# Attention softmax: moving the sink logit's placement from VectorE to ScalarE and folding it into the row maximum differently

A Trainium2 kernel in raw Bass, reviewed for correctness before it was run.

## The reference

~~~python
import jax, jax.numpy as jnp
from jax import lax
import numpy as np
D_MODEL = 2048
BATCH = 1
SEQ = 512
DEPTH = 2
GRID_W = 64
CTX_LEN = 256
HEAD_DIM = 128
N_Q_HEADS = 12
N_KV_HEADS = 4
GQA_GROUP = N_Q_HEADS // N_KV_HEADS
WINDOW = 128
BLOCK = WINDOW
ATTN_WIDTH = N_Q_HEADS * HEAD_DIM
KV_WIDTH = N_KV_HEADS * HEAD_DIM
FOURIER_WIDTH = D_MODEL - ATTN_WIDTH
FOURIER_GROUPS = 4
FOURIER_GROUP_DIM = FOURIER_WIDTH // FOURIER_GROUPS
MIX0_WIDTH = ATTN_WIDTH + FOURIER_WIDTH
SPLIT0 = (ATTN_WIDTH, ATTN_WIDTH + KV_WIDTH, ATTN_WIDTH + 2 * KV_WIDTH,
          ATTN_WIDTH + 2 * KV_WIDTH + FOURIER_WIDTH)
IN0_WIDTH = ATTN_WIDTH + 2 * KV_WIDTH + FOURIER_WIDTH + MIX0_WIDTH
POOL_WINDOWS = (2, 4, 8, 16)
POOL_GROUPS = len(POOL_WINDOWS)
POOL_WIDTH = D_MODEL
POOL_GROUP_DIM = POOL_WIDTH // POOL_GROUPS
IN1_WIDTH = 2 * POOL_WIDTH
ROPE_BASE = 10000.0
ROPE_PAIRS_PER_AXIS = HEAD_DIM // 4
RMS_EPS = 1e-6
kernel_name = "hybrid_swa_fourier_pool_prefix_dit"
def rmsnorm(x, g):
    xf = x.astype(jnp.float32)
    y = xf * lax.rsqrt(jnp.mean(xf * xf, axis=-1, keepdims=True) + RMS_EPS)
    return (y * g.astype(jnp.float32)).astype(x.dtype)
def adaln(cond, w_mod, b_mod):
    m = jax.nn.silu(cond) @ w_mod + b_mod
    return jnp.split(m, 3, axis=-1)
def axial_rope(rows):
    row = jnp.repeat(jnp.arange(rows, dtype=jnp.float32), GRID_W)
    col = jnp.tile(jnp.arange(GRID_W, dtype=jnp.float32), rows)
    inv = 1.0 / (ROPE_BASE ** (jnp.arange(ROPE_PAIRS_PER_AXIS, dtype=jnp.float32) / ROPE_PAIRS_PER_AXIS))
    ang = jnp.stack([row[:, None] * inv, col[:, None] * inv], axis=1)
    return jnp.cos(ang), jnp.sin(ang)
def apply_rope(x, cos, sin):
    B, S, H, _ = x.shape
    xr = x.reshape(B, S, H, 2, 2, ROPE_PAIRS_PER_AXIS).astype(jnp.float32)
    x1, x2 = xr[..., 0, :], xr[..., 1, :]
    cs, sn = cos[None, :, None], sin[None, :, None]
    out = jnp.stack([x1 * cs - x2 * sn, x2 * cs + x1 * sn], axis=-2)
    return out.reshape(B, S, H, HEAD_DIM).astype(x.dtype)
def sink_logits(sink, lead_shape):
    s = sink.astype(jnp.float32).reshape(1, N_KV_HEADS, GQA_GROUP, 1, 1)
    return jnp.broadcast_to(s, lead_shape + (1,))
def windowed_attention(q, k, v, k_ctx, v_ctx, sink):
    B, S = q.shape[:2]
    C = k_ctx.shape[1]
    nblk = S // BLOCK
    scale = HEAD_DIM ** -0.5
    pad = ((0, 0), (WINDOW, WINDOW), (0, 0), (0, 0))
    kp = jnp.pad(k, pad)
    vp = jnp.pad(v, pad)
    qb = q.reshape(B, nblk, BLOCK, N_KV_HEADS, GQA_GROUP, HEAD_DIM).transpose(1, 0, 2, 3, 4, 5)
    def attend_block(args):
        n, qn = args
        kw = lax.dynamic_slice_in_dim(kp, n * BLOCK, BLOCK + 2 * WINDOW, axis=1)
        vw = lax.dynamic_slice_in_dim(vp, n * BLOCK, BLOCK + 2 * WINDOW, axis=1)
        s_win = jnp.einsum('bqkgd,bjkd->bkgqj', qn, kw).astype(jnp.float32) * scale
        s_ctx = jnp.einsum('bqkgd,bjkd->bkgqj', qn, k_ctx).astype(jnp.float32) * scale
        kpos = n * BLOCK - WINDOW + jnp.arange(BLOCK + 2 * WINDOW)
        qpos = n * BLOCK + jnp.arange(BLOCK)
        valid = (jnp.abs(kpos[None, :] - qpos[:, None]) <= WINDOW) & (kpos >= 0)[None, :] & (kpos < S)[None, :]
        s_win = jnp.where(valid, s_win, -jnp.inf)
        logits = jnp.concatenate([sink_logits(sink, s_win.shape[:-1]), s_ctx, s_win], axis=-1)
        p = jax.nn.softmax(logits, axis=-1)
        p_ctx = p[..., 1:1 + C].astype(v.dtype)
        p_win = p[..., 1 + C:].astype(v.dtype)
        return (jnp.einsum('bkgqj,bjkd->bqkgd', p_ctx, v_ctx)
                + jnp.einsum('bkgqj,bjkd->bqkgd', p_win, vw))
    out = lax.map(attend_block, (jnp.arange(nblk), qb))
    return out.transpose(1, 0, 2, 3, 4, 5).reshape(B, S, ATTN_WIDTH)
def context_attention(q, k, v, sink):
    B, C = q.shape[:2]
    qg = q.reshape(B, C, N_KV_HEADS, GQA_GROUP, HEAD_DIM)
    s = jnp.einsum('bqkgd,bjkd->bkgqj', qg, k).astype(jnp.float32) * (HEAD_DIM ** -0.5)
    logits = jnp.concatenate([sink_logits(sink, s.shape[:-1]), s], axis=-1)
    p = jax.nn.softmax(logits, axis=-1)[..., 1:].astype(v.dtype)
    return jnp.einsum('bkgqj,bjkd->bqkgd', p, v).reshape(B, C, ATTN_WIDTH)
def fourier_mix(f, w_f):
    B, N, _ = f.shape
    fg = f.reshape(B, N, FOURIER_GROUPS, FOURIER_GROUP_DIM).astype(jnp.float32)
    z = jnp.fft.fft2(fg, axes=(1, 3), norm="ortho").real.astype(f.dtype)
    return jnp.einsum('bngc,gcd->bngd', z, w_f).reshape(B, N, FOURIER_WIDTH)
def multiscale_pool(u, w_grp, layer_scale):
    B, N, _ = u.shape
    ug = u.reshape(B, N, POOL_GROUPS, POOL_GROUP_DIM)
    cs = jnp.concatenate([jnp.zeros((B, 1, POOL_GROUPS, POOL_GROUP_DIM), jnp.float32),
                          jnp.cumsum(ug.astype(jnp.float32), axis=1)], axis=1)
    t = jnp.arange(N)[:, None]
    w = jnp.array(POOL_WINDOWS, dtype=jnp.int32)[None, :]
    lo = jnp.clip(t - w // 2, 0, N)
    hi = jnp.clip(t - w // 2 + w, 0, N)
    gidx = jnp.arange(POOL_GROUPS)[None, :]
    win_sum = cs[:, hi, gidx, :] - cs[:, lo, gidx, :]
    mean = win_sum / (hi - lo).astype(jnp.float32)[None, :, :, None]
    pooled = (mean - ug.astype(jnp.float32)).astype(u.dtype)
    y = jnp.einsum('bngc,gcd->bngd', pooled, w_grp).reshape(B, N, POOL_WIDTH)
    return y * layer_scale
def attn_fourier_layer(x, ctx, c, c_ctx, cos, sin, norm_g, w_mod, b_mod, w_in, sink, w_f, w_out, need_ctx_out):
    B, S, _ = x.shape
    C = ctx.shape[1]
    shift, scale, gate = adaln(c, w_mod, b_mod)
    shift_c, scale_c, gate_c = adaln(c_ctx, w_mod, b_mod)
    h = rmsnorm(x, norm_g) * (1.0 + scale[:, None]) + shift[:, None]
    hc = rmsnorm(ctx, norm_g) * (1.0 + scale_c) + shift_c
    q, k, v, f, z = jnp.split(h @ w_in, SPLIT0, axis=-1)
    q = apply_rope(q.reshape(B, S, N_Q_HEADS, HEAD_DIM), cos, sin)
    k = apply_rope(k.reshape(B, S, N_KV_HEADS, HEAD_DIM), cos, sin)
    v = v.reshape(B, S, N_KV_HEADS, HEAD_DIM)
    if need_ctx_out:
        qc, kc, vc, fc, zc = jnp.split(hc @ w_in, SPLIT0, axis=-1)
    else:
        kc, vc = jnp.split(hc @ w_in[:, ATTN_WIDTH:ATTN_WIDTH + 2 * KV_WIDTH], 2, axis=-1)
    kc = kc.reshape(B, C, N_KV_HEADS, HEAD_DIM)
    vc = vc.reshape(B, C, N_KV_HEADS, HEAD_DIM)
    y = jnp.concatenate([windowed_attention(q, k, v, kc, vc, sink), fourier_mix(f, w_f)], axis=-1)
    x = x + gate[:, None] * ((y * jax.nn.silu(z)) @ w_out)
    if need_ctx_out:
        qc = qc.reshape(B, C, N_Q_HEADS, HEAD_DIM)
        yc = jnp.concatenate([context_attention(qc, kc, vc, sink), fourier_mix(fc, w_f)], axis=-1)
        ctx = ctx + gate_c * ((yc * jax.nn.silu(zc)) @ w_out)
    return x, ctx
def pool_branch(h, w_in, w_grp, layer_scale, w_out):
    u, z = jnp.split(h @ w_in, 2, axis=-1)
    return (multiscale_pool(u, w_grp, layer_scale) * jax.nn.silu(z)) @ w_out
def pool_layer(x, ctx, c, c_ctx, norm_g, w_mod, b_mod, w_in, w_grp, layer_scale, w_out, need_ctx_out):
    shift, scale, gate = adaln(c, w_mod, b_mod)
    h = rmsnorm(x, norm_g) * (1.0 + scale[:, None]) + shift[:, None]
    x = x + gate[:, None] * pool_branch(h, w_in, w_grp, layer_scale, w_out)
    if need_ctx_out:
        shift_c, scale_c, gate_c = adaln(c_ctx, w_mod, b_mod)
        hc = rmsnorm(ctx, norm_g) * (1.0 + scale_c) + shift_c
        ctx = ctx + gate_c * pool_branch(hc, w_in, w_grp, layer_scale, w_out)
    return x, ctx
def setup_inputs(seed: int = 0) -> dict:
    key = jax.random.key(seed)
    ks = jax.random.split(key, 20)
    D = D_MODEL
    nrm = jax.random.normal
    f32 = jnp.float32
    return {
        "x": nrm(ks[0], (BATCH, SEQ, D), f32),
        "c": nrm(ks[1], (BATCH, D), f32),
        "ctx": nrm(ks[2], (BATCH, CTX_LEN, D), f32),
        "c_ctx": nrm(ks[3], (D,), f32),
        "l0_norm": 1.0 + 0.1 * nrm(ks[4], (D,), f32),
        "l0_w_mod": nrm(ks[5], (D, 3 * D), f32) * (0.5 * D ** -0.5),
        "l0_b_mod": 0.02 * nrm(ks[6], (3 * D,), f32),
        "l0_w_in": nrm(ks[7], (D, IN0_WIDTH), f32) * D ** -0.5,
        "l0_sink": nrm(ks[8], (N_Q_HEADS,), f32),
        "l0_w_f": nrm(ks[9], (FOURIER_GROUPS, FOURIER_GROUP_DIM, FOURIER_GROUP_DIM), f32) * FOURIER_GROUP_DIM ** -0.5,
        "l0_w_out": nrm(ks[10], (MIX0_WIDTH, D), f32) * MIX0_WIDTH ** -0.5,
        "l1_norm": 1.0 + 0.1 * nrm(ks[11], (D,), f32),
        "l1_w_mod": nrm(ks[12], (D, 3 * D), f32) * (0.5 * D ** -0.5),
        "l1_b_mod": 0.02 * nrm(ks[13], (3 * D,), f32),
        "l1_w_in": nrm(ks[14], (D, IN1_WIDTH), f32) * D ** -0.5,
        "l1_w_grp": nrm(ks[15], (POOL_GROUPS, POOL_GROUP_DIM, POOL_GROUP_DIM), f32) * POOL_GROUP_DIM ** -0.5,
        "l1_scale": 1.0 + 0.1 * nrm(ks[16], (POOL_WIDTH,), f32),
        "l1_w_out": nrm(ks[17], (POOL_WIDTH, D), f32) * POOL_WIDTH ** -0.5,
        "final_norm": 1.0 + 0.1 * nrm(ks[18], (D,), f32),
    }
def reference(x, c, ctx, c_ctx,
              l0_norm, l0_w_mod, l0_b_mod, l0_w_in, l0_sink, l0_w_f, l0_w_out,
              l1_norm, l1_w_mod, l1_b_mod, l1_w_in, l1_w_grp, l1_scale, l1_w_out,
              final_norm):
    ROWS = x.shape[1] // GRID_W
    cos, sin = axial_rope(ROWS)
    layer_params = [
        (l0_norm, l0_w_mod, l0_b_mod, l0_w_in, l0_sink, l0_w_f, l0_w_out),
        (l1_norm, l1_w_mod, l1_b_mod, l1_w_in, l1_w_grp, l1_scale, l1_w_out),
    ]
    for i in range(DEPTH):
        need_ctx_out = any(j % 2 == 0 for j in range(i + 1, DEPTH))
        if i % 2 == 0:
            x, ctx = attn_fourier_layer(x, ctx, c, c_ctx, cos, sin, *layer_params[i], need_ctx_out)
        else:
            x, ctx = pool_layer(x, ctx, c, c_ctx, *layer_params[i], need_ctx_out)
    return rmsnorm(x, final_norm)
_drawn_inputs = setup_inputs
def setup_inputs(seed=0):
    import zlib
    import numpy as np
    out = dict(_drawn_inputs(seed))
    spreads = {}
    factors = {'ctx': 4.68,
     'l0_norm': 4.558,
     'l0_b_mod': 7.149,
     'l0_sink': 8.0,
     'l1_b_mod': 4.23,
     'l1_scale': 15.145,
     'l1_norm': 3.361}
    for name, (base, spread) in spreads.items():
        noise = np.random.default_rng([zlib.crc32(name.encode()), seed]).standard_normal(out[name].shape)
        drawn = base * np.exp(spread * noise) if base else spread * noise
        out[name] = __import__('jax').numpy.asarray(drawn.astype(out[name].dtype))
    for name, factor in factors.items():
        out[name] = (out[name] * factor).astype(out[name].dtype)
    return out
~~~

## The kernel before

This version passed the check below.

Parts that the change does not touch are left out, as marked.

~~~python
from contextlib import ExitStack
import numpy as np
import concourse.bass as bass
from concourse import mybir
P = 128
D = 2048
SEQ = 512
CTX = 256
KT = D // P
GROUP = 4
QUADRANT = P // 4
COLS = GROUP * P
HALVES = KT // 2
HEADS, KV_HEADS = 12, 4
GQA = HEADS // KV_HEADS
BLOCKS = SEQ // P
CTX_TILES = CTX // P
STEPS = BLOCKS * GQA
FG = 4
POOL_WINDOWS = (16, 8, 4, 2)
PAD = 8
WIDE = SEQ + 2 * PAD
SCALE = float(P) ** -0.5
EPS = 1e-6
MASKED = -1.0e30
RAW_SLOTS = 4
# ... lines 27 to 29 left out
PAIRS = KT // 2
BATCHES = PAIRS * GROUP
BATCH_SLOTS = 4
RAW_LANDINGS = len(range(0, BATCHES, BATCH_SLOTS))
assert RAW_LANDINGS == len(range(1, BATCHES, BATCH_SLOTS))
B_K, B_V, B_F, B_Q, B_Z, B_O, B_U, B_Z1, B_O1 = starts(1, 1, 1, 3, 4, 4, 4, 4)
LOWER, UPPER = (0, 1, 2, 3), (4, 5, 6, 7)
BANKS = ([LOWER, (6, 7, 4, 5), (2, 3, 0, 1), UPPER, LOWER, UPPER] + [LOWER] * 4 + [UPPER, LOWER] * 8)
POOL_BANKS = (UPPER, LOWER, UPPER, LOWER)
M_Z, M_O, M_U, M_O1, M_END = starts(7, 2, 4, 1, 2)[1:]
EARLY_JOBS = [(2,) * 7 + (0,), (2,) * 7 + (0,), (2,) + (1,) * 7, (2,) + (1,) * 7, (2, 2) + (1,) * 6]
# ... lines 41 to 43 left out
EARLY = KT - GROUP
SQ_X, SQ_C, SQ_0, SQ_1 = starts(KT, PAIRS, KT)
SUM_0, SUM_1, SUM_END = starts(2 + KT, 2 + KT - GROUP)
PIECES, PIECES_BEFORE = 8, 3
V_C, V_BM0, V_BMB, V_G0, V_G1, V_GF, V_LS, V_SINK, V_END = starts(
    2 * KT, 4 * KT, 4 * KT, KT, KT, KT, KT, HEADS)
ALU = mybir.AluOpType
ACT = mybir.ActivationFunctionType
AX = mybir.AxisListType
# ... lines 53 to 68 left out
def block_tiles(n):
    return max(n - 1, 0), min(n + 2, BLOCKS)
def score_width(k):
    first, end = block_tiles(k // GQA)
    return (end - first) * P + CTX + 1
UNIT_SLOTS = (2, 4, 6, 7, 9, 10, 13)
QUERY_SLOTS = (2, 5, 8)
TILE_SLOTS = (2, 4, 6, 7, 9, 11)
JOB_SLOTS = (1, 3, 5, 8, 9, 11, 12)
BANK_STEPS = (3, 2, 2, 2, 3, 2, 2, 3, 2, 2, 3, 2, 2, 2)
assert sum(BANK_STEPS) == GROUP * HALVES
BLOCK_SLOTS = (4, 7, 10, 13)
LATE_POOL_TILES = (0, 1, 2, 3)
MIXER_SLOT, FFT_SLOT = 5, 1
# ... lines 83 to 90 left out
KEY_STEPS = opening_steps(3, (2, 1, 1, 0, 0, 1, 1, 1, 1) + (0, 2) * 10, 0, GROUP * HALVES)
CONTEXT_STEPS = opening_steps(7, (4, 0, 0, 0, 2) + (0, 2) * 10, 0, GROUP * HALVES)
SUM_X_STEP, SUM_C_STEP = 1, 5
AWAKE_STEP, AWAKE_PRODUCTS = 3, 5
CONTEXT_SLOTS = 4
BY_TILES = 2
SPLIT_ORDER = [(p, v) for p in range(PAIRS) for v in range(2)]
def split_at(p, v):
    return 2 * SPLIT_ORDER.index((p, v))
MASK_TILES = 3 + CTX_TILES + 1
BIAS_BANKS = (0, 4)
HALF = SEQ // 2
EVEN_TILES, ODD_TILES = 3, 2
EVEN_COLS, ODD_COLS = HALF + 1, HALF - 1
TURN_COLS = EVEN_TILES * EVEN_COLS + ODD_TILES * ODD_COLS
def build(nc, mod0, weights, modb, cond_in, xT, ctxT, vectors, wf, ident_in, masks_in, rope_in, dft_tok_in,
          dft_ch_in, edges_in, outT):
    with ExitStack() as whole:
        def sb(name, shape, dt, scope=whole):
            return scope.enter_context(nc.sbuf_tensor(name, shape, dt))
        def sem(name):
            return whole.enter_context(nc.semaphore(name))
# ... lines 113 to 176 left out
        probs_cols = 5 * P + 1
        probs = [kv_part(k_rope, [probs_cols]), tmp[:].rearrange("p a n -> p (a n)")[:, 0:probs_cols]]
        ident = kv_part(k_rope + 5 * P + 2, [P])
        key_raw = kv_part(k_rope, [2, COLS])
# ... lines 181 to 187 left out
        ps = whole.enter_context(nc.psum_tensor("ps", [P, 8, 512], F32))
        ps_flat = ps[:].rearrange("p b n -> p (b n)")
        ROW_BANKS, TOK_BANK, ROOT_BANKS = (6, 7), 4, (5, 6)
# ... lines 191 to 201 left out
        def turned_tiles(k, dst):
            tiles, j = score_width(k) // P, k % GQA
            return (dst[:, 0:tiles, j * P:(j + 1) * P],
                    ps_flat[:, 6 * 512:6 * 512 + tiles * P].rearrange("p (t q) -> p t q", q=P))
        S_END = 6 * 512 - 256
        raw_landed = [sem(f"raw_landed{i}") for i in range(RAW_SLOTS)]
        chunk_landed = [sem(f"chunk_landed{i}") for i in range(2)]
        batch_landed = [sem(f"batch_landed{i}") for i in range(4)]
        first_key_landed, key_landed = sem("first_key_landed"), sem("key_landed")
        x_landed = [sem(f"x_landed{i}") for i in range(4)]
        res_landed = sem("res_landed")
        ctx_landed, vec_landed, rope_landed = sem("ctx_landed"), sem("vec_landed"), sem("rope_landed")
        fft_landed, attn_landed, stored = sem("fft_landed"), sem("attn_landed"), sem("stored")
        ones_ready, own = sem("ones_ready"), sem("own")
        cond_tanh, cond_ready = sem("cond_tanh"), sem("cond_ready")
        mod_used, mod0_ready, tokens_summed = sem("mod_used"), sem("mod0_ready"), sem("tokens_summed")
        sink_placed, masking_begun = sem("sink_placed"), sem("masking_begun")
        acc_step, modv_ready = sem("acc_step"), sem("modv_ready")
        cond_row_landed, cond_row_tanh = sem("cond_row_landed"), sem("cond_row_tanh")
        cond_row_ready = sem("cond_row_ready")
        squared, sq_summed, sq_added = sem("squared"), sem("sq_summed"), sem("sq_added")
        ctx_added, ctx_root_ready = sem("ctx_added"), sem("ctx_root_ready")
        ctx_root_spread, ctx_eye_landed = sem("ctx_root_spread"), sem("ctx_eye_landed")
        ssum_hi_ready, ssum_lo_ready = sem("ssum_hi_ready"), sem("ssum_lo_ready")
        ssum_done, var_ready, rstd_ready = sem("ssum_done"), sem("var_ready"), sem("rstd_ready")
        hi_ready, lo_ready, weights_used = sem("hi_ready"), sem("lo_ready"), sem("weights_used")
        tile_ready, split_hi, split_done = sem("tile_ready"), sem("split_hi"), sem("split_done")
        bank_done, bank_free = sem("bank_done"), sem("bank_free")
        cbank_done, cbank_free = sem("cbank_done"), sem("cbank_free")
        roped = sem("roped")
        mixer_done, mixer_ready = sem("mixer_done"), sem("mixer_ready")
        ft_done, ft_ready, fft_done, fft_free = sem("ft_done"), sem("ft_ready"), sem("fft_done"), sem("fft_free")
# ... lines 234 to 320 left out
        def _(act):
            def hi(n, j, grp=0, free=True):
# ... lines 323 to 331 left out
                elif free and j <= HALVES:
                    act.wait_ge(weights_used, (n - grp) * (HALVES - 1) + (j - 1))
                nc.scalar.copy(w_hi[:, j % 2], src).then_inc(hi_ready, 1)
            def square(t):
                if t >= 3:
# ... lines 337 to 355 left out
            def group(n, b, evac=None, ctx_banks=None, side=None, grp=0, begun=False):
# ... lines 357 to 361 left out
                if evac:
                    for m in range(GROUP):
                        act.wait_ge(bank_done, b * GROUP + m + 1)
                        nc.scalar.copy(evac(m), ps[:, BANKS[b][m]]).then_inc(bank_free, 1)
                else:
                    act.wait_ge(bank_done, (b + 1) * GROUP)
                if ctx_banks:
                    act.wait_ge(cbank_done, ctx_banks)
                hi(n, HALVES + 1)
            act.dma_start(vec[:], vectors).then_inc(vec_landed, 16)
            act.wait_ge(vec_landed, 16)
            nc.scalar.activation(cond_t[:].rearrange("p t v -> p (t v)"), vec[:, V_C:V_BM0], ACT.Tanh,
# ... lines 374 to 392 left out
            split_pair(0, 1)
            nc.scalar.copy(rstd_c, ps[:, 5, 0:CTX]).then_inc(rstd_ready, 1)
            hi(G_K, 1, free=False)
            split_pair(1, 0)
# ... lines 397 to 431 left out
            def keys_and_first_queries(i):
                piece(k_hi[:, 0:SEQ], keys[:, i])
                piece(k_hi[:, SEQ:], keys_c[:, i])
                piece(q_hi[:, 0], main[:, bass.ds(i * GQA + FG, GQA), 0:P])
            for m in range(GROUP):
                act.wait_ge(bank_done, m + 1)
                nc.scalar.copy(keys[:, m], ps[:, BANKS[B_K][m]]).then_inc(bank_free, 1)
            act.wait_ge(cbank_done, GROUP)
            hi(G_K, HALVES + 1)
# ... lines 441 to 444 left out
            def copy_mixers(s):
                if s == MIXER_SLOT:
                    for g in range(FG):
                        act.wait_ge(mixer_done, 2 * (g // 2) + 2)
                        nc.scalar.copy(mixer[:, g], ps[:, 4 + g // 2, (g % 2) * 2 * P:(g % 2 + 1) * 2 * P]
                                       ).then_inc(mixer_ready, 1)
            group(G_F, B_F, lambda m: main[:, m], side=copy_mixers)
            def fourier_beside(s):
                g, f = s - FFT_SLOT, s - FFT_SLOT - 1
                if 0 <= g < FG:
                    act.wait_ge(ft_done, g + 1)
                    if g >= 2:
                        act.wait_ge(fft_done, g - 1)
                    nc.scalar.copy(half_ft[:, g % 2].rearrange("p t n -> p (t n)"),
                                   ps_flat[:, 0:(EVEN_TILES + ODD_TILES) * P]).then_inc(ft_ready, 1)
                if 0 <= f < FG:
# ... lines 461 to 463 left out
                    out = ps[:, 2 + f % 2]
                    nc.scalar.copy(main[:, f, 0:HALF + 1:HALF], out[:, 0:HALF + 1:HALF])
                    nc.scalar.copy(tmp[:, f % 2, 0:ODD_COLS], out[:, EVEN_COLS:]).then_inc(odd_ready, 1)
            group(G_Q, B_Q, lambda m: main[:, GROUP + m], side=fourier_beside)
            group(G_Q + 1, B_Q + 1, lambda m: main[:, 2 * GROUP + m],
# ... lines 469 to 474 left out
            group(G_Q + 2, B_Q + 2, lambda m: main[:, 3 * GROUP + m], side=before_attention)
            def tanh_bank(b, ready, m):
                act.wait_ge(bank_done, b * GROUP + (m + 1))
                act.wait_ge(tile_ready, ready + (m - 1))
                nc.scalar.activation(tmp[:, m % 2, 0:SEQ], ps[:, m], ACT.Tanh, scale=0.5).then_inc(tanh_done, 1)
            def residual_squares(b, added, t0, tiles=range(GROUP)):
                for m in tiles:
                    act.wait_ge(bank_free, b * GROUP + (m + 1))
                    act.wait_ge(sq_added, added + (m + 1))
                    nc.scalar.activation(tmp[:, m % 2, 0:SEQ], main[:, t0 + m], ACT.Square).then_inc(squared, 1)
            def reload_x(q):
                act.wait_ge(split_done, H_MIX0 + 4 * q + 4)
                act.dma_start(main[:, 4 * q:4 * q + 4].rearrange("p t n -> p (t n)"), xT[q]).then_inc(res_landed, 16)
            def exponent(i, k):
                width = score_width(k)
                act.wait_ge(negmax_ready, i * STEPS + (k + 1))
                nc.scalar.activation(probs[k % 2][:, 0:width], probs[k % 2][:, 0:width], ACT.Exp,
                                     bias=stat[:, 1, k % 2:k % 2 + 1], scale=SCALE,
                                     accum_out=stat[:, 2, k % 2:k % 2 + 1]).then_inc(exp_done, 1)
            def attention(i, first=False, last=False):
                for k in range(STEPS + 2):
                    if k == 1:
                        piece(v_hi[:, 0:BLOCKS], values[:, :, bass.ds(i * P, P)])
                        piece(v_hi[:, BLOCKS:], values_c[:, :, bass.ds(i * P, P)])
                    if k in QUERY_SLOTS:
                        n = QUERY_SLOTS.index(k) + 1
                        if n >= 2:
                            act.wait_ge(scores_done, i * STEPS + GQA * (n - 1))
                        piece(q_hi[:, n % 2], main[:, bass.ds(i * GQA + FG, GQA), n * P:(n + 1) * P])
                    if 1 <= k <= STEPS:
                        act.wait_ge(turned, i * STEPS + k)
                        nc.scalar.copy(*turned_tiles(k - 1, pt_hi)).then_inc(pt_hi_ready, 1)
                    if k < STEPS and (k or first):
                        exponent(i, k)
                    if k in UNIT_SLOTS:
# ... lines 510 to 516 left out
                    elif first and k % 3 == 1 and k < 3 * GROUP:
                        m = k // 3
                        swap(3 * GROUP + m, main[:, 3 * GROUP + m], scratch, 3 * GROUP + m)
                    if last and k in TILE_SLOTS:
                        for t in (2 * TILE_SLOTS.index(k), 2 * TILE_SLOTS.index(k) + 1):
                            split(H_MIX0 + t, main[:, t], h_hi[:, t])
                    if last and k in (7, 10, 13):
                        reload_x((7, 10, 13).index(k))
                    if k == STEPS and not last:
                        act.wait_ge(scores_done, i * STEPS + STEPS)
                        keys_and_first_queries(i + 1)
                if last:
                    act.wait_ge(bank_done, (B_Z + GROUP) * GROUP)
                    hi(i + G_Z, HALVES + 1)
                for m in range(GROUP):
                    tanh_bank(i + B_Z, i * GROUP + T_MIX0, m)
                if not last:
                    exponent(i + 1, 0)
                    hi(i + G_Z, HALVES + 1)
            attention(0, first=True)
            with act.Fori(1, KV_HEADS - 1) as i:
                attention(i)
            attention(KV_HEADS - 1, last=True)
            hi(G_O, 2)
            for t in range(EARLY, KT):
                split(H_MIX0 + t, main[:, t], h_hi[:, t])
            def scaled_hi(t):
                nc.scalar.activation(h_hi[:, t], main[:, t], ACT.Identity,
                                     scale=gain[:, 2, t:t + 1]).then_inc(split_hi, 1)
            def scale_beside(s):
                if s == 0:
                    act.wait_ge(gain_ready, 1)
                if 2 * s < EARLY:
                    scaled_hi(2 * s)
                    scaled_hi(2 * s + 1)
# ... lines 552 to 559 left out
            def pooled_hi(g, kt):
                act.wait_ge(ubuf_free, GROUP * (g + 1) + kt + 1)
                if g:
                    act.wait_ge(p_used, GROUP * (g - 1) + kt + 1)
                nc.scalar.copy(p_hi[:, kt], pooled[:, GROUP * g + kt]).then_inc(p_hi_ready, 1)
            def root_beside(s):
                if s == 0:
                    act.wait_ge(sq_added, SUM_1)
                    nc.scalar.copy(ssum_hi, ssum).then_inc(ssum_hi_ready, 1)
                if s == 3:
                    root(3, rstd[:])
# ... lines 571 to 575 left out
            for g in range(GROUP):
# ... lines 577 to 581 left out
                for m in range(GROUP):
                    t = GROUP * g + m
                    act.wait_ge(p_used, GROUP * (g + 1))
                    nc.scalar.activation(pooled[:, t], ps[:, POOL_BANKS[g][m]], ACT.Identity,
                                         scale=vec[:, V_LS + t:V_LS + t + 1]).then_inc(grp_free, 1)
            def tanh_gate(g, m):
                act.wait_ge(z_ready, g * GROUP + m + 1)
# ... lines 589 to 603 left out
            for i in range(GROUP - 1):
                group(G_O1 + i, B_O1 + i, side=gate_beside(GROUP - 1) if i == 0 else None, grp=1)
                residual_squares(B_O1 + i, SUM_1 + i * GROUP, i * GROUP, range(GROUP if i < GROUP - 2 else 2))
                if i == 0:
                    act.dma_start(eye, ident_in).then_inc(eye_landed, 16)
                    act.wait_ge(squared, SQ_1 + GROUP)
                    for t in LATE_POOL_TILES:
                        nc.scalar.activation(main[:, t], main[:, t], ACT.Identity,
                                             scale=vec[:, V_GF + t:V_GF + t + 1]).then_inc(gained, 1)
            def half_squares(h):
                for m in range(GROUP):
# ... lines 615 to 636 left out
            act.wait_ge(root_spread, 3)
            nc.scalar.copy(rstd[:, halves[1]], ps[:, ROOT_BANKS[1], halves[1]]).then_inc(root_copied, 1)
            for k in range(0, len(LATE_POOL_TILES), 2):
                act.wait_ge(pool_out, k + 2)
# ... lines 641 to 643 left out
        def _(dve):
# ... lines 645 to 651 left out
            def job(cg, j):
                half = j % 2
                dve.wait_ge(chunk_landed[half], (cg * GROUP + (j // 2 + 1)) * 16)
                nc.vector.tensor_tensor_reduce(
                    out=modchunk[:, half], in0=modchunk[:, half], in1=cond_row[:, half * (D // 2):(half + 1) * (D // 2)],
                    scale=0.5, scalar=0.0, op0=ALU.mult, op1=ALU.add,
                    accum_out=modacc[:, half, j // 2:j // 2 + 1]).then_inc(acc_step, 1)
            def reduced(cg):
                dve.wait_ge(acc_step, cg * HALVES + HALVES)
                chain.link(nc.vector.tensor_tensor(modsum[:], modacc[:, 0], modacc[:, 1], ALU.add))
                nc.vector.tensor_tensor(modv_flat[:, bass.ds(cg * GROUP, GROUP)], modsum[:],
                                        vec[:, bass.ds(cg * GROUP + V_BMB, GROUP)], ALU.add).then_inc(modv_ready, 1)
            def set_of_jobs(cg):
                def at(s):
# ... lines 666 to 669 left out
            def early_jobs(stage):
# ... lines 671 to 678 left out
                return at
            def group(n, jobs=None, finish=None, side=None, last=False, begun=False):
                for s in range(HALVES - 1 if not last else HALVES - 2):
                    if s or not begun:
# ... lines 683 to 703 left out
            def split(index, x, hi_part, dst, shift=None):
# ... lines 705 to 708 left out
                else:
                    ins = nc.vector.scalar_tensor_tensor(out=dst, in0=x, scalar=shift, in1=h, op0=ALU.add,
                                                         op1=ALU.subtract)
                ins.then_inc(split_done, 1)
            def rotate_part(k, x, t, part):
# ... lines 714 to 718 left out
                else:
                    nc.vector.tensor_tensor(x, x, t, ALU.add).then_inc(roped, 1)
            def rotate_beside(first, x):
                def side(s):
# ... lines 723 to 727 left out
            def residual(b, t0, layer_gate):
                for m in range(GROUP):
                    dve.wait_ge(bank_done, b * GROUP + (m + 1))
                    t = t0 + m
                    nc.vector.scalar_tensor_tensor(out=main[:, t], in0=ps[:, BANKS[b][m]],
                                                   scalar=modv[:, layer_gate, t:t + 1], in1=main[:, t], op0=ALU.mult,
                                                   op1=ALU.add).then_inc(bank_free, 1)
            def clear_sum():
                for half in range(2):
                    nc.vector.memset(ssum[:, half * CTX:(half + 1) * CTX], 0.0).then_inc(sq_added, 1)
            def add_squares(index, added, tiles=range(GROUP)):
                for m in tiles:
                    dve.wait_ge(squared, index + (m + 1))
                    dve.wait_ge(sq_added, added + (m + 2))
                    nc.vector.tensor_tensor(ssum, ssum, tmp[:, m % 2, 0:SEQ], ALU.add).then_inc(sq_added, 1)
            def gate_tile(i, m):
                dve.wait_ge(tanh_done, i * GROUP + (m + 1))
                t = tmp[:, m % 2, 0:SEQ]
                nc.vector.scalar_tensor_tensor(out=t, in0=t, scalar=1.0, in1=ps[:, m], op0=ALU.add,
                                               op1=ALU.mult).then_inc(bank_free, 1)
                dve.wait_ge(bank_free, i * GROUP + (B_Z * GROUP + m + 1))
                x = main[:, i * GROUP + m]
                nc.vector.scalar_tensor_tensor(out=x, in0=x, scalar=0.5, in1=t,
                                               op0=ALU.mult, op1=ALU.mult).then_inc(tile_ready, 1)
            nc.vector.memset(ones, 1.0).then_inc(ones_ready, 1)
            nc.vector.memset(cond_cols, 0.0)
            dve.wait_ge(cond_tanh, 1)
            c_in = vec[:, V_C:V_BM0].rearrange("p (t v) -> p t v", v=2)
            chain.link(nc.vector.scalar_tensor_tensor(out=cond[:], in0=cond_t[:], scalar=1.0, in1=c_in,
                                                      op0=ALU.add, op1=ALU.mult))
            chain.link(nc.vector.tensor_scalar(cond[:], cond[:], 0.5, None, ALU.mult))
            nc.vector.tensor_copy(cond_cols[:, :, 0:2], cond[:]).then_inc(cond_ready, 1)
            sinks = vec[:, V_SINK:V_END]
            nc.vector.tensor_scalar(sinks, sinks, 1.0 / SCALE, None, ALU.mult).then_inc(sink_placed, 1)
            for t in range(1, KT):
                dve.wait_ge(squared, t + 1)
                if t > 1:
                    dve.wait_ge(sq_summed, t - 1)
                nc.vector.tensor_tensor(rstd_x, rstd_x, tmp[:, t % 2, 0:SEQ], ALU.add).then_inc(sq_summed, 1)
            dve.wait_ge(tokens_summed, 1)
            variance(1, ps[:, 0], rstd_x, SEQ)
            biases = vec[:, V_BM0:V_BMB].rearrange("p (a t v) -> p a t v", a=2, v=2)
            def modulation(p):
                pair = slice(2 * p, 2 * p + 2)
                dve.wait_ge(mod_used, GROUP * (p + 1))
                chain.link(nc.vector.transpose(mod_turned, ps[:, ROW_BANKS[p % 2], 0:P]))
                turned = mod_turned.rearrange("p (a t q) -> p a t q", a=2, q=QUADRANT)[:, :, :, 0:2]
                nc.vector.tensor_tensor(mod0_v[:, :, pair], turned, biases[:, :, pair], ALU.add).then_inc(mod0_ready, 1)
                dve.wait_ge(mod0_ready, p + 1)
                for v in range(2):
                    ins = nc.vector.scalar_tensor_tensor(out=gain[:, v, pair], in0=mod0_v[:, 1, pair, v], scalar=1.0,
                                                         in1=vec[:, V_G0 + 2 * p:V_G0 + 2 * p + 2], op0=ALU.add,
                                                         op1=ALU.mult)
                chain.link(ins)
# ... lines 782 to 796 left out
            for j in range(1, PAIRS):
                dve.wait_ge(squared, SQ_C + j + 1)
                if j > 1:
                    dve.wait_ge(ctx_added, j - 1)
                nc.vector.tensor_tensor(sum_c, sum_c, context_square(j), ALU.add).then_inc(ctx_added, 1)
            dve.wait_ge(tokens_summed, 2)
            chain.link(nc.vector.tensor_scalar(tok_stat[:, 0, 0:CTX_TILES], ps[:, 5, 0:CTX_TILES], 1.0 / D, EPS,
                                               ALU.mult, ALU.add))
            nc.vector.reciprocal(tok_stat[:, 1, 0:CTX_TILES], tok_stat[:, 0, 0:CTX_TILES]).then_inc(var_ready, 1)
            dve.wait_ge(ctx_root_spread, 1)
# ... lines 807 to 816 left out
            for k in range(2):
                half = slice(k * (D // 2), (k + 1) * (D // 2))
                dve.wait_ge(cond_row_tanh, k + 1)
                nc.vector.scalar_tensor_tensor(out=cond_row[:, half], in0=row_tanh, scalar=1.0,
                                               in1=cond_row[:, half], op0=ALU.add,
                                               op1=ALU.mult).then_inc(cond_row_ready, 1)
            def finish_keys():
# ... lines 824 to 831 left out
            def fold(g):
                dve.wait_ge(bank_free, B_F * GROUP + g + 1)
                nc.vector.tensor_copy(folded[:, g, 0, 0:1], main[:, g, 0:1])
                near, far = main[:, g, 1:HALF], main[:, g, SEQ - 1:HALF:-1]
                nc.vector.tensor_tensor(folded[:, g, 0, 1:], near, far, ALU.add)
                nc.vector.tensor_tensor(folded[:, g, 1, 1:], near, far, ALU.subtract).then_inc(fold_ready, 1)
            def fourier_beside(s):
# ... lines 839 to 842 left out
                if 0 <= g < FG:
                    dve.wait_ge(odd_ready, g + 1)
                    even, odd = ps[:, 2 + g % 2, 1:HALF], tmp[:, g % 2, 0:ODD_COLS]
                    nc.vector.tensor_tensor(main[:, g, 1:HALF], even, odd, ALU.subtract)
                    nc.vector.tensor_tensor(main[:, g, SEQ - 1:HALF:-1], even, odd, ALU.add).then_inc(fft_free, 1)
            finish_keys()
            lo(G_K, HALVES + 1)
# ... lines 850 to 855 left out
            fold(1)
            group(G_Q, early_jobs(2), side=fourier_beside)
            group(G_Q + 1, early_jobs(3), side=rotate_beside(GROUP, lambda m: main[:, GROUP + m]))
            def piece(count, dst, src, hi_part):
                dve.wait_ge(piece_hi, count)
                nc.vector.tensor_tensor(dst, src, hi_part.bitcast(F32), ALU.subtract).then_inc(piece_ready, 1)
            def keys_and_first_queries(i):
                piece(i * PIECES + 1, k_lo[:, 0:SEQ], keys[:, i], k_hi[:, 0:SEQ])
                piece(i * PIECES + 2, k_lo[:, SEQ:], keys_c[:, i], k_hi[:, SEQ:])
                piece(i * PIECES + 3, q_lo[:, 0], main[:, bass.ds(i * GQA + FG, GQA), 0:P], q_hi[:, 0])
            def before_attention(s):
                rotate_beside(2 * GROUP, lambda m: main[:, 2 * GROUP + m])(s)
                if s == GROUP + 1:
                    keys_and_first_queries(0)
            group(G_Q + 2, early_jobs(4), side=before_attention)
            def place_sink(i, k):
                last = score_width(k) - 1
                nc.vector.tensor_copy(probs[k % 2][:, last:last + 1],
                                      vec[:, bass.ds(i * GQA + (V_SINK + k % GQA), 1)]).then_inc(sink_placed, 1)
            def maximum(i, k):
                par, last, n = k % 2, score_width(k) - 1, k // GQA
                masked, raw_scores = probs[par][:, 0:last], ps_flat[:, S_END - last:S_END]
                if n < BLOCKS - 1:
                    mask = masks[:].rearrange("p a n -> p (a n)")[:, (n == 0) * P:(n == 0) * P + last]
                else:
                    mask = masks[:].rearrange("p (b a) n -> p b (a n)", b=2)[:, :, 0:2 * P]
                    masked, raw_scores = (s.rearrange("p (b n) -> p b n", b=2) for s in (masked, raw_scores))
                dve.wait_ge(scores_done, i * STEPS + (k + 1))
                dve.wait_ge(sink_placed, i * STEPS + (k + 2))
                dve.sem_inc(masking_begun, 1)
                chain.link(nc.vector.tensor_tensor_reduce(
                    out=masked, in0=raw_scores, in1=mask, scale=1.0,
                    scalar=probs[par][:, last:last + 1], op0=ALU.add, op1=ALU.max, accum_out=stat[:, 0, par:par + 1]))
                nc.vector.tensor_scalar(stat[:, 1, par:par + 1], stat[:, 0, par:par + 1], -SCALE, None,
                                        ALU.mult).then_inc(negmax_ready, 1)
            def probabilities(i, k):
                par = k % 2
                dve.wait_ge(exp_done, i * STEPS + (k + 1))
                chain.link(nc.vector.reciprocal(stat[:, 3, par:par + 1], stat[:, 2, par:par + 1]))
                p = probs[par][:, 0:score_width(k) - 1]
                nc.vector.tensor_scalar(p, p, stat[:, 3, par:par + 1], None, ALU.mult).then_inc(probs_ready, 1)
            def attention(i, first=False, last=False):
                for k in range(STEPS + 2):
                    if k in BLOCK_SLOTS:
                        n = BLOCK_SLOTS.index(k)
                        dve.wait_ge(pv_done, i * BLOCKS + (n + 1))
                        nc.vector.tensor_scalar(main[:, bass.ds(i * GQA + FG, GQA), n * P:(n + 1) * P],
                                                ps[:, 7, P:512].rearrange("p (j q) -> p j q", j=GQA),
                                                1.0, None, ALU.mult).then_inc(y_done, 1)
                    if k < STEPS and (k or first):
                        maximum(i, k)
                    if k in QUERY_SLOTS:
                        n = QUERY_SLOTS.index(k) + 1
                        piece(i * PIECES + (5 + n), q_lo[:, n % 2],
                              main[:, bass.ds(i * GQA + FG, GQA), n * P:(n + 1) * P], q_hi[:, n % 2])
                    if 1 <= k <= STEPS:
                        dve.wait_ge(pt_hi_ready, i * STEPS + k)
                        lo_part, turned_part = turned_tiles(k - 1, pt_lo)
                        hi_part, _ = turned_tiles(k - 1, pt_hi)
                        nc.vector.tensor_tensor(lo_part, turned_part, hi_part.bitcast(F32),
                                                ALU.subtract).then_inc(pt_ready, 1)
                    if k < STEPS and (k or first):
                        probabilities(i, k)
                    if k < STEPS - 1:
                        place_sink(i, k + 1)
                    if k == 1:
                        piece(i * PIECES + 4, v_lo[:, 0:BLOCKS], values[:, :, bass.ds(i * P, P)], v_hi[:, 0:BLOCKS])
                        piece(i * PIECES + 5, v_lo[:, BLOCKS:], values_c[:, :, bass.ds(i * P, P)], v_hi[:, BLOCKS:])
                    if k in UNIT_SLOTS:
                        s = UNIT_SLOTS.index(k)
                        if s < HALVES - 2 or last:
                            lo(i + G_Z, s + 2)
                    for j, slot in enumerate(JOB_SLOTS):
                        if slot == k and not (first or last):
                            job(i + (M_Z - 1), j)
                    if last and k in TILE_SLOTS:
                        for t in (2 * TILE_SLOTS.index(k), 2 * TILE_SLOTS.index(k) + 1):
                            split(H_MIX0 + t, main[:, t], h_hi[:, t], h_lo[:, t])
                    if first and 2 <= k:
                        m, part = divmod(k - 2, 3)
                        for turn in ((0,), (1, 2), ())[part]:
                            rotate_part(3 * GROUP + m, main[:, 3 * GROUP + m], scratch[:], turn)
                    if k == STEPS and not last:
                        keys_and_first_queries(i + 1)
                        place_sink(i + 1, 0)
                        dve.wait_ge(y_done, i * BLOCKS + (BLOCKS - 1))
                        gate_tile(i, 0)
                    if k == STEPS + 1 and not last:
                        gate_tile(i, 1)
                        lo(i + G_Z, HALVES)
                dve.wait_ge(y_done, i * BLOCKS + BLOCKS)
                if last:
                    lo(i + G_Z, HALVES + 1)
                    for m in range(GROUP):
                        gate_tile(i, m)
                else:
                    gate_tile(i, 2)
                    maximum(i + 1, 0)
                    gate_tile(i, 3)
                    probabilities(i + 1, 0)
                    lo(i + G_Z, HALVES + 1)
                    if not first:
                        job(i + (M_Z - 1), HALVES - 1)
                        reduced(i + (M_Z - 1))
            dve.wait_ge(attn_landed, 32)
            dve.wait_ge(sink_placed, 1)
            place_sink(0, 0)
            attention(0, first=True)
            with dve.Fori(1, KV_HEADS - 1) as i:
                chain.loop(i, 2 * STEPS + 1, first=1)
                attention(i)
            chain.end(KV_HEADS - 2)
            attention(KV_HEADS - 1, last=True)
            lo(G_O, 2)
            for t in range(EARLY, KT):
                split(H_MIX0 + t, main[:, t], h_hi[:, t], h_lo[:, t])
            def scaled_lo(t):
                dve.wait_ge(split_hi, H_L1 + t + 1)
                nc.vector.scalar_tensor_tensor(out=h_lo[:, t], in0=main[:, t], scalar=gain[:, 2, t:t + 1],
                                               in1=h_hi[:, t].bitcast(F32), op0=ALU.mult,
                                               op1=ALU.subtract).then_inc(split_done, 1)
            def clear_beside(s):
# ... lines 978 to 984 left out
            for i in range(GROUP):
                if i == 0:
                    dve.wait_ge(modv_ready, GROUP)
                if i == GROUP - 1:
                    dve.wait_ge(modv_ready, M_O + 3)
                    nc.vector.scalar_tensor_tensor(out=gain[:, 2], in0=modv[:, 2], scalar=1.0, in1=vec[:, V_G1:V_GF],
                                                   op0=ALU.add, op1=ALU.mult).then_inc(gain_ready, 1)
                    nc.vector.tensor_scalar(vec[:, V_LS:V_SINK], vec[:, V_LS:V_SINK], 0.5, None, ALU.mult)
                group(G_O + i, set_of_jobs(M_O + i), lambda: residual(B_O + i, i * GROUP, 0),
                      side=(clear_beside, None, None, scale_beside)[i], begun=i == 0)
# ... lines 995 to 1077 left out
            def gate_pooled(g, m):
# ... lines 1079 to 1083 left out
                nc.vector.scalar_tensor_tensor(out=pooled[:, t], in0=tmp[:, m % 2, 0:SEQ], scalar=1.0,
                                               in1=pooled[:, t], op0=ALU.add, op1=ALU.mult).then_inc(tile_ready, 1)
            def gate_beside(g):
                def side(s):
# ... lines 1088 to 1121 left out
            def half_residual(h, m):
                dve.wait_ge(bank_done, (B_O1 + 3 + h) * GROUP + (2 * (m // 2) + 2, m + 1)[h])
                t = EARLY + m
                nc.vector.scalar_tensor_tensor(out=main[:, t, halves[h]], in0=half_banks[h][m],
                                               scalar=modv[:, 3, t:t + 1], in1=main[:, t, halves[h]], op0=ALU.mult,
                                               op1=ALU.add).then_inc(bank_free, 1)
            def first_residual():
                for m in range(GROUP):
# ... lines 1130 to 1175 left out
        def _(pe):
# ... lines 1177 to 1362 left out
            def scores(i, k):
# ... lines 1364 to 1367 left out
                if k:
                    pe.wait_ge(negmax_ready, i * STEPS + k)
                qh, ql = q_hi[:, n % 2, j], q_lo[:, n % 2, j]
                at, window, past = 512 - (end - first) * P, slice(first * P, end * P), slice(SEQ, SEQ + CTX)
                three(ps[:, 4, at:512], qh, ql, k_hi[:, window], k_lo[:, window], True, True)
                three(ps[:, 5, 0:CTX], qh, ql, k_hi[:, past], k_lo[:, past], True, True).then_inc(scores_done, 1)
            def turn(i, k):
                pe.wait_ge(probs_ready, i * STEPS + (k + 1))
                if k and k % GQA == 0:
                    pe.wait_ge(y_done, i * BLOCKS + k // GQA)
                for t in range(score_width(k) // P):
                    ins = nc.tensor.transpose(ps_flat[:, 6 * 512 + t * P:6 * 512 + (t + 1) * P],
                                              probs[k % 2][:, t * P:(t + 1) * P], ident)
                ins.then_inc(turned, 1)
            def attend(i, n):
                first, end = block_tiles(n)
                tiles = list(range(first, end)) + [BLOCKS, BLOCKS + 1]
                pe.wait_ge(pt_ready, i * STEPS + GQA * (n + 1))
                if n == 0:
                    pe.wait_ge(piece_ready, i * PIECES + 5)
# ... lines 1388 to 1589 left out
def kernel(**inputs):
# ... lines 1591 to 1595 left out
    for name, a in {**layouts(**{k: np.asarray(v) for k, v in inputs.items()}), **constants()}.items():
        arrays[f"in_{name}"] = np.ascontiguousarray(a)
        args.append(nc.dram_tensor(f"in_{name}", a.shape, mybir.dt.from_np(a.dtype), kind="ExternalInput").ap())
    out = nc.dram_tensor("out", (2, KT // 2, P, SEQ), F32, kind="ExternalOutput").ap()
# ... lines 1600 to 1604 left out
~~~

## The change

The change takes the per-step sink copy off VectorE, which carries the heavier load in the attention loop. VectorE now reduces the masked scores from `MASKED` and brings in the sink as a pointer scalar with `ALU.max` in the operation that already multiplies by `-SCALE`. ScalarE copies the sink into the last probability column just before its `Exp`. The running `sink_placed` count becomes a single `sinks_ready` signal.

~~~diff
--- before.py
+++ after.py
@@ -214,9 +214,9 @@
         fft_landed, attn_landed, stored = sem("fft_landed"), sem("attn_landed"), sem("stored")
         ones_ready, own = sem("ones_ready"), sem("own")
         cond_tanh, cond_ready = sem("cond_tanh"), sem("cond_ready")
         mod_used, mod0_ready, tokens_summed = sem("mod_used"), sem("mod0_ready"), sem("tokens_summed")
-        sink_placed, masking_begun = sem("sink_placed"), sem("masking_begun")
+        sinks_ready, masking_begun = sem("sinks_ready"), sem("masking_begun")
         acc_step, modv_ready = sem("acc_step"), sem("modv_ready")
         cond_row_landed, cond_row_tanh = sem("cond_row_landed"), sem("cond_row_tanh")
         cond_row_ready = sem("cond_row_ready")
         squared, sq_summed, sq_added = sem("squared"), sem("sq_summed"), sem("sq_added")
@@ -486,8 +486,9 @@
                 act.wait_ge(split_done, H_MIX0 + 4 * q + 4)
                 act.dma_start(main[:, 4 * q:4 * q + 4].rearrange("p t n -> p (t n)"), xT[q]).then_inc(res_landed, 16)
             def exponent(i, k):
                 width = score_width(k)
+                nc.scalar.copy(probs[k % 2][:, width - 1:width], vec[:, bass.ds(i * GQA + (V_SINK + k % GQA), 1)])
                 act.wait_ge(negmax_ready, i * STEPS + (k + 1))
                 nc.scalar.activation(probs[k % 2][:, 0:width], probs[k % 2][:, 0:width], ACT.Exp,
                                      bias=stat[:, 1, k % 2:k % 2 + 1], scale=SCALE,
                                      accum_out=stat[:, 2, k % 2:k % 2 + 1]).then_inc(exp_done, 1)
@@ -532,8 +533,9 @@
                     tanh_bank(i + B_Z, i * GROUP + T_MIX0, m)
                 if not last:
                     exponent(i + 1, 0)
                     hi(i + G_Z, HALVES + 1)
+            act.wait_ge(sinks_ready, 1)
             attention(0, first=True)
             with act.Fori(1, KV_HEADS - 1) as i:
                 attention(i)
             attention(KV_HEADS - 1, last=True)
@@ -757,9 +759,9 @@
                                                       op0=ALU.add, op1=ALU.mult))
             chain.link(nc.vector.tensor_scalar(cond[:], cond[:], 0.5, None, ALU.mult))
             nc.vector.tensor_copy(cond_cols[:, :, 0:2], cond[:]).then_inc(cond_ready, 1)
             sinks = vec[:, V_SINK:V_END]
-            nc.vector.tensor_scalar(sinks, sinks, 1.0 / SCALE, None, ALU.mult).then_inc(sink_placed, 1)
+            nc.vector.tensor_scalar(sinks, sinks, 1.0 / SCALE, None, ALU.mult).then_inc(sinks_ready, 1)
             for t in range(1, KT):
                 dve.wait_ge(squared, t + 1)
                 if t > 1:
                     dve.wait_ge(sq_summed, t - 1)
@@ -867,12 +869,8 @@
                 rotate_beside(2 * GROUP, lambda m: main[:, 2 * GROUP + m])(s)
                 if s == GROUP + 1:
                     keys_and_first_queries(0)
             group(G_Q + 2, early_jobs(4), side=before_attention)
-            def place_sink(i, k):
-                last = score_width(k) - 1
-                nc.vector.tensor_copy(probs[k % 2][:, last:last + 1],
-                                      vec[:, bass.ds(i * GQA + (V_SINK + k % GQA), 1)]).then_inc(sink_placed, 1)
             def maximum(i, k):
                 par, last, n = k % 2, score_width(k) - 1, k // GQA
                 masked, raw_scores = probs[par][:, 0:last], ps_flat[:, S_END - last:S_END]
                 if n < BLOCKS - 1:
@@ -880,14 +878,14 @@
                 else:
                     mask = masks[:].rearrange("p (b a) n -> p b (a n)", b=2)[:, :, 0:2 * P]
                     masked, raw_scores = (s.rearrange("p (b n) -> p b n", b=2) for s in (masked, raw_scores))
                 dve.wait_ge(scores_done, i * STEPS + (k + 1))
-                dve.wait_ge(sink_placed, i * STEPS + (k + 2))
                 dve.sem_inc(masking_begun, 1)
                 chain.link(nc.vector.tensor_tensor_reduce(
                     out=masked, in0=raw_scores, in1=mask, scale=1.0,
-                    scalar=probs[par][:, last:last + 1], op0=ALU.add, op1=ALU.max, accum_out=stat[:, 0, par:par + 1]))
-                nc.vector.tensor_scalar(stat[:, 1, par:par + 1], stat[:, 0, par:par + 1], -SCALE, None,
+                    scalar=MASKED, op0=ALU.add, op1=ALU.max, accum_out=stat[:, 0, par:par + 1]))
+                nc.vector.tensor_scalar(stat[:, 1, par:par + 1], stat[:, 0, par:par + 1],
+                                        vec[:, bass.ds(i * GQA + (V_SINK + k % GQA), 1)], -SCALE, ALU.max,
                                         ALU.mult).then_inc(negmax_ready, 1)
             def probabilities(i, k):
                 par = k % 2
                 dve.wait_ge(exp_done, i * STEPS + (k + 1))
@@ -915,10 +913,8 @@
                         nc.vector.tensor_tensor(lo_part, turned_part, hi_part.bitcast(F32),
                                                 ALU.subtract).then_inc(pt_ready, 1)
                     if k < STEPS and (k or first):
                         probabilities(i, k)
-                    if k < STEPS - 1:
-                        place_sink(i, k + 1)
                     if k == 1:
                         piece(i * PIECES + 4, v_lo[:, 0:BLOCKS], values[:, :, bass.ds(i * P, P)], v_hi[:, 0:BLOCKS])
                         piece(i * PIECES + 5, v_lo[:, BLOCKS:], values_c[:, :, bass.ds(i * P, P)], v_hi[:, BLOCKS:])
                     if k in UNIT_SLOTS:
@@ -936,9 +932,8 @@
                         for turn in ((0,), (1, 2), ())[part]:
                             rotate_part(3 * GROUP + m, main[:, 3 * GROUP + m], scratch[:], turn)
                     if k == STEPS and not last:
                         keys_and_first_queries(i + 1)
-                        place_sink(i + 1, 0)
                         dve.wait_ge(y_done, i * BLOCKS + (BLOCKS - 1))
                         gate_tile(i, 0)
                     if k == STEPS + 1 and not last:
                         gate_tile(i, 1)
@@ -957,10 +952,8 @@
                     if not first:
                         job(i + (M_Z - 1), HALVES - 1)
                         reduced(i + (M_Z - 1))
             dve.wait_ge(attn_landed, 32)
-            dve.wait_ge(sink_placed, 1)
-            place_sink(0, 0)
             attention(0, first=True)
             with dve.Fori(1, KV_HEADS - 1) as i:
                 chain.loop(i, 2 * STEPS + 1, first=1)
                 attention(i)
~~~

## The check

The check is the build for the chip, then a run in the instruction-level simulator with its race detector on. The run must end, and the outputs must be finite and agree with the reference within bounds. The ways it can end:

A. it passes
B. a data race: two accesses to the same memory (SBUF, PSUM or DRAM) that nothing orders, a PSUM bank conflict among them
C. a semaphore race: a wait that different increments can meet, or an increment or clear that is not ordered with a wait and can change what the wait sees
D. deadlock or hang: instructions wait on each other for ever, whether the build finds the cycle, the simulator stops, or the run times out
E. NaN or inf turns up in an output or on the way
F. wrong values: finite, but they differ from the reference by more than the check allows
G. a read of memory that was never written or still holds another tile's data, or an access out of bounds
H. the build refuses the kernel: no space, an operand or instruction that the hardware rules do not allow, or a check of the builder such as low-precision accumulation
I. the chip stops the program with an error

## The review, before the run

**Sink column, ScalarE write then ScalarE read (least trusted).** `exponent` now begins with `nc.scalar.copy(probs[k % 2][:, width - 1:width], vec[...])`, which carries no `then_inc`. The next ScalarE engine instruction is the `ACT.Exp` activation over `probs[k % 2][:, 0:width]`. It reads that same column and also overwrites it.

The only wait between them is `act.wait_ge(negmax_ready, i * STEPS + (k + 1))`. `negmax_ready` comes from VectorE's `maximum(i, k)`, which depends on `scores_done` from TensorE and on its own chain. Neither of those waits for the copy, so the count can already be met when the copy issues. Nothing proves that the copy has landed before the activation reads column 512 (k = 0 to 2 and 9 to 11) or column 640 (k = 3 to 8).

The Trainium skill's VectorE page says that issue order on one engine does not make a read-after-write safe, and it reports stale reads for a ScalarE result as well.

The kernel itself follows that rule:
- The old `maximum` had `dve.wait_ge(sink_placed, i * STEPS + (k + 2))` for a sink that VectorE had written itself.
- `gate_tile` waits on its own `bank_free`.
- `chain.link` sits between dependent VectorE operations.
- On ScalarE, `act.wait_ge(squared, SQ_1 + GROUP)` waits on ScalarE's own squares before `main[:, t]` is scaled in place.

The new pair has no such wait. It is first reached in `attention(0)` at k = 0.

**Sink column against earlier users.** Widths are 513, 641, 641 and 513 for the four blocks. At k = 9, column 512 of `probs[1]` was a score column for k = 7, read by `turn(i, 7)`. ScalarE has already passed `act.wait_ge(turned, i * STEPS + 9)`, so turns 0 to 8 are done. At k = 10 the wait covers turn 8 for `probs[0]`. Safe.

**`probs[1]` aliases `tmp`.** `gate_tile(i, 3)` reads `tmp` before `probabilities(i + 1, 0)` in VectorE order. ScalarE reaches the k = 1 copy only after turn (i + 1, 0), which waits on `probs_ready`. Safe.

**`probs[0]` aliases `key_raw`.** Those weights were split for `G_K`. ScalarE passes the `bank_done` waits of the query groups before attention, and the key products precede those. Safe from the visible code; the full layout of this storage is not shown.

**`vec` sinks.** ScalarE waits `sinks_ready >= 1` once before `attention(0)`, and the producer increments it once. VectorE lost its explicit wait, but many `chain.link` waits on later VectorE instructions fall between the scaling and `maximum(0, 0)`. `chain.link(ins)` in `modulation`, which links only the last of two writes, already relies on the same in-order completion. Safe.

**Counts.** Each trip of the VectorE loop has 12 chain links in `maximum`, 12 in `probabilities` and 1 in `reduced`. That is 25 = `2 * STEPS + 1`, unchanged. `negmax_ready`, `exp_done` and `probs_ready` still rise 12 per head. No visible use of `sink_placed` remains. No deadlock found: the copy adds no new wait inside the loop.

**Numerics.** `max(max(scores, MASKED), sink / SCALE) * -SCALE` equals the old maximum seeded with the sink. `Exp` still sums the sink through `accum_out`. A wrong result is unlikely to be seen first.

**Operands.** In `Fori`, the pointer scalar of `tensor_scalar` now has a register-held offset; before, the same slice was only a tensor input. A builder refusal is a modest risk. A pointer scalar beside an immediate in one instruction is fine.

Chances: A 8%, B 80%, C 1%, D 1%, E 1%, F 1%, G 1%, H 6%, I 1%.

Forecast: B

## The result

The version failed with a data race.

~~~text
RaceCondition: Single-core race (core 0)
READ(kvmem) without proper synchronization with prior op WRITE(kvmem) which is Activation instruction #209, but this READ is only synchronized with Activation instructions through #208.
Prior Instruction I-729 : ACT TensorCopy wait:S[sinks_ready]>=1 out=[dt.float32@kvmem_set+6656:[[7168, 128], [1, 1]]] in=[dt.float32@vec_set+224:[[236, 128], [1, 1]]] 
Current Instruction I-731 : ACT Activation wait:S[negmax_ready]>=1 out=[dt.float32@kvmem_set+6144:[[7168, 128], [1, 513]], dt.float32@stat_set+4:[[8, 128], [1, 1]]] in=[dt.float32@kvmem_set+6144:[[7168, 128], [1, 513]], dt.float32@stat_set+2:[[8, 128], [1, 1]], 0.08838834764831845, 0] func=ActivationFunctionType.Exp  update:S[exp_done]++1
~~~

## The repair

A later version passed the same check. Against the failing version:

~~~diff
--- before.py
+++ after.py
@@ -209,19 +209,19 @@
         batch_landed = [sem(f"batch_landed{i}") for i in range(4)]
         first_key_landed, key_landed = sem("first_key_landed"), sem("key_landed")
         x_landed = [sem(f"x_landed{i}") for i in range(4)]
         res_landed = sem("res_landed")
         ctx_landed, vec_landed, rope_landed = sem("ctx_landed"), sem("vec_landed"), sem("rope_landed")
         fft_landed, attn_landed, stored = sem("fft_landed"), sem("attn_landed"), sem("stored")
         ones_ready, own = sem("ones_ready"), sem("own")
         cond_tanh, cond_ready = sem("cond_tanh"), sem("cond_ready")
         mod_used, mod0_ready, tokens_summed = sem("mod_used"), sem("mod0_ready"), sem("tokens_summed")
-        sinks_ready, masking_begun = sem("sinks_ready"), sem("masking_begun")
+        sinks_ready, sink_placed, masking_begun = sem("sinks_ready"), sem("sink_placed"), sem("masking_begun")
         acc_step, modv_ready = sem("acc_step"), sem("modv_ready")
         cond_row_landed, cond_row_tanh = sem("cond_row_landed"), sem("cond_row_tanh")
         cond_row_ready = sem("cond_row_ready")
         squared, sq_summed, sq_added = sem("squared"), sem("sq_summed"), sem("sq_added")
         ctx_added, ctx_root_ready = sem("ctx_added"), sem("ctx_root_ready")
         ctx_root_spread, ctx_eye_landed = sem("ctx_root_spread"), sem("ctx_eye_landed")
         ssum_hi_ready, ssum_lo_ready = sem("ssum_hi_ready"), sem("ssum_lo_ready")
         ssum_done, var_ready, rstd_ready = sem("ssum_done"), sem("var_ready"), sem("rstd_ready")
         hi_ready, lo_ready, weights_used = sem("hi_ready"), sem("lo_ready"), sem("weights_used")
@@ -481,19 +481,21 @@
                 for m in tiles:
                     act.wait_ge(bank_free, b * GROUP + (m + 1))
                     act.wait_ge(sq_added, added + (m + 1))
                     nc.scalar.activation(tmp[:, m % 2, 0:SEQ], main[:, t0 + m], ACT.Square).then_inc(squared, 1)
             def reload_x(q):
                 act.wait_ge(split_done, H_MIX0 + 4 * q + 4)
                 act.dma_start(main[:, 4 * q:4 * q + 4].rearrange("p t n -> p (t n)"), xT[q]).then_inc(res_landed, 16)
             def exponent(i, k):
                 width = score_width(k)
-                nc.scalar.copy(probs[k % 2][:, width - 1:width], vec[:, bass.ds(i * GQA + (V_SINK + k % GQA), 1)])
+                nc.scalar.copy(probs[k % 2][:, width - 1:width],
+                               vec[:, bass.ds(i * GQA + (V_SINK + k % GQA), 1)]).then_inc(sink_placed, 1)
+                act.wait_ge(sink_placed, i * STEPS + (k + 1))
                 act.wait_ge(negmax_ready, i * STEPS + (k + 1))
                 nc.scalar.activation(probs[k % 2][:, 0:width], probs[k % 2][:, 0:width], ACT.Exp,
                                      bias=stat[:, 1, k % 2:k % 2 + 1], scale=SCALE,
                                      accum_out=stat[:, 2, k % 2:k % 2 + 1]).then_inc(exp_done, 1)
             def attention(i, first=False, last=False):
                 for k in range(STEPS + 2):
                     if k == 1:
                         piece(v_hi[:, 0:BLOCKS], values[:, :, bass.ds(i * P, P)])
                         piece(v_hi[:, BLOCKS:], values_c[:, :, bass.ds(i * P, P)])
~~~

## Which parts matter

Each of these was run through the same check:

- only the part of the repair at lines 218 to 218 (from `sinks_ready, masking_begun = sem("sinks_ready"), sem("masking_begun")`) of the failing version: failed with a data race, as before

## Why

The fault is in `exponent(i, k)`. The change puts `nc.scalar.copy(probs[k % 2][:, width - 1:width], vec[...])` there with no `then_inc`. The `ACT.Exp` activation that follows reads `probs[k % 2][:, 0:width]`, which includes that column.

The only wait between the two is `act.wait_ge(negmax_ready, i * STEPS + (k + 1))`. `negmax_ready` is raised by VectorE in `maximum`. That operation waits on `scores_done` and its own chain, and it no longer touches the sink column. Meeting that count therefore says nothing about the copy.

The message is the first call, i = 0 and k = 0:
- `score_width(0)` is 2 * 128 + 256 + 1 = 513, so the sink column is 512. The copy writes `kvmem_set+6656`, which is 6144 + 512, the last of the 513 columns that the activation reads from `kvmem_set+6144`.
- `V_SINK` is 32 + 64 + 64 + 4 * 16 = 224, which matches the copy's input `vec_set+224`.
- The activation's wait is `S[negmax_ready]>=1`, which is `0 * STEPS + 1`.

The copy is Activation instruction #209. The checker finds the read ordered after Activation instructions through #208 only. The copy's own `wait:S[sinks_ready]>=1` orders it after the scaling of the sinks, and orders nothing after it. Sharing one engine gives no credit for the copy's completion.

In the old code, VectorE placed the sink and raised `sink_placed`, and `maximum` waited for it before raising `negmax_ready`. The change removed that count together with its wait, and the new copy got no replacement.

Two edits of the repair act together:
- `.then_inc(sink_placed, 1)` on the copy signals its completion.
- `act.wait_ge(sink_placed, i * STEPS + (k + 1))` holds the activation until that copy has completed.

The count is exact. `exponent` runs 12 times per head, counting `exponent(i + 1, 0)` at the end of head i as the first of the next head. The copy for (i, k) is thus increment number 12 * i + k + 1. Only these copies raise `sink_placed`, so no later increment can stand in, because the next copy comes after this wait.

This is a cure, not a silenced check. The activation now waits for the write it reads, and the repaired version passed.

The declaration `sem("sink_placed")` only supplies the semaphore. Run alone, it failed with the same race. The increment without the wait, and the wait without the increment, were not run separately. By the code, the increment alone orders nothing, and the wait alone would never be met.

The new `MASKED` seed, the `ALU.max` with the sink as a pointer scalar, and the removal of VectorE's sink waits are untouched by the repair. They passed as they stand, so they are not part of the fault. The race detector stopped at the first pair. That the same pair would be reported at later k and i follows from the code but was not run.

## On a chip

It could do harm, though nothing shown measures this exact pair. The Trainium skill's VectorE page reports stale reads between back-to-back operations of one engine with no semaphore, a ScalarE accumulator output used as the next operation's `scale` among them, and a stale sink column here would put a wrong term in the softmax sum. The column is the last of 513 or 641 in the activation's stream, at least about 0.43 µs in at the ScalarE page's 0.833 ns per element, so the copy may often land in time; the code does not guarantee it.

## The review in hindsight

The review named both the fault and the letter. The deciding step was to ask what `negmax_ready` depends on, and to find that "Neither of those waits for the copy". It then checked this against the kernel's own habit of waiting on same-engine semaphores, such as `act.wait_ge(squared, SQ_1 + GROUP)`. It also placed the first occurrence correctly: column 512, `attention(0)`, k = 0.

Its other findings held as far as the runs show. The repaired version kept the new maximum, the register-offset pointer scalar and VectorE without its explicit sink wait, and it passed. The 6% kept for a builder refusal was therefore not needed, but from the code alone it was reasonable caution.

## What to carry to other kernels

When an operation moves to the engine that consumes its result, do not assume that program order replaces the semaphore; give the producer a `then_inc` and the consumer a wait on that count. A wait that already stands before the consumer helps only if its increment depends on the new producer's completion, so trace who raises it. When a change deletes a counted semaphore, list every write and read it ordered and find what orders each pair now.
